# A change to a kernel

A Trainium2 kernel in raw Bass. Each change is traced through the code before it is run; then its result is given, and at the end why.

## The inputs

From the reference program:

~~~python
D_MODEL = 1024
BATCH = 1
SEQ = 1024
DEPTH = 1
GRID_W = 64
D_MIX = D_MODEL
D_CONV = D_MIX // 2
D_ATTN = D_MIX - D_CONV
HEAD_DIM = 64
N_HEADS = D_ATTN // HEAD_DIM
CONV_WIDTH = 31
NA_ROWS = 8
NA_COLS = 16
D_FF = -(-8 * D_MODEL // (3 * 256)) * 256
D_IN = 2 * D_CONV + 3 * D_ATTN
EPS = 1e-6
CHUNK = 64
POOL_WIDTH = D_MODEL // 2
POOL_WINDOWS = (2, 4, 8, 16)
N_POOL_GROUPS = len(POOL_WINDOWS)
POOL_GROUP = POOL_WIDTH // N_POOL_GROUPS
SB_WIDTH = D_MODEL - POOL_WIDTH
SB_HEAD_DIM = 64
SB_HEADS = SB_WIDTH // SB_HEAD_DIM
Q_BLOCK = 128
D_FF_2 = 4 * D_MODEL
PLE_DIM = 256
IN_WIDTH = POOL_WIDTH + 3 * SB_WIDTH
_drawn_inputs = setup_inputs
def setup_inputs(seed=0):
    out = dict(first_inputs(seed))
    for name, value in second_inputs(seed + 1).items():
        if name != "x":
            out[name + "_2"] = value
    return out
def setup_inputs(seed=0):
    import zlib
    import numpy as np
    out = dict(_drawn_inputs(seed))
    spreads = {}
    factors = {'norm1_g': 4.86,
     'q_norm_g': 8.0,
     'k_norm_g': 8.0,
     'rpb': 5.461,
     'dw_bias': 10.656,
     'conv_ln_g': 18.336,
     'conv_ln_b': 17.838,
     'norm2_g': 3.87,
     'pool_scale_2': 21.576,
     'g_ple_2': 19.654,
     'g_mix_pre_2': 8.0,
     'g_sb_2': 8.0,
     'g_mix_post_2': 8.0,
     'g_mlp_pre_2': 8.0,
     'g_mlp_post_2': 8.0}
    for name, (base, spread) in spreads.items():
        noise = np.random.default_rng([zlib.crc32(name.encode()), seed]).standard_normal(out[name].shape)
        drawn = base * np.exp(spread * noise) if base else spread * noise
        out[name] = __import__('jax').numpy.asarray(drawn.astype(out[name].dtype))
    for name, factor in factors.items():
        out[name] = (out[name] * factor).astype(out[name].dtype)
    return out
~~~

## The kernel

This version passes the check below. Parts that the changes do not touch are left out, as marked.

~~~python
import concourse.bass as bass
from concourse import mybir
from contextlib import ExitStack
T = 1024
D = 1024
P = 128
KD = D // P
H2 = T // 2
EPS = 1e-6
GRID_W, ROWS, NA_ROWS, NA_COLS = 64, 16, 8, 16
HEADS, DH = 8, 64
TAPS = 31
PADT = TAPS // 2
FF1, FF2 = 2816, 4096
G = 4
NG1, TAIL = FF1 // P // G, FF1 // P % G
NG2 = FF2 // P // G
MASKED = -1.0e30
WINDOWS = (2, 4, 8, 16)
U_GLU = 0
U_QKV = U_GLU + 8
U_OUT = U_QKV + 12
U_FF = U_OUT + 8
U_TAIL = U_FF + NG1 * 3 * G
U_POOL = U_TAIL + 2 * TAIL + 4
U_QKV2 = U_POOL + 4
U_OUT2 = U_QKV2 + 12
U_MLP = U_OUT2 + 8
U_PLEP = U_MLP + NG2 * 2 * G
U_PLEG = U_PLEP + 4
U_END = U_PLEG + 8
class Chain:
    def __init__(self, eng, sem):
        self.eng, self.sem, self.base, self.local, self.i, self.per = eng, sem, 0, 0, None, 0
    def __call__(self, ins):
        ins.then_inc(self.sem, 1)
        self.local += 1
        return self.local
    def wait(self, mark=None):
        mark = self.local if mark is None else mark
        value = self.base + mark
        self.eng.wait_ge(self.sem, value if self.i is None else self.i * self.per + value)
    def enter(self, i, per):
        self.base, self.local, self.i, self.per = self.base + self.local, 0, i, per
    def leave(self, turns):
        assert self.local == self.per, (self.local, self.per)
        self.base, self.local, self.i = self.base + turns * self.per, 0, None
def key_rows(rp):
    first = [min(max(r - NA_ROWS // 2, 0), ROWS - NA_ROWS) for r in (2 * rp, 2 * rp + 1)]
    return first[0], first[1] + NA_ROWS - first[0]
def sb_tiles():
    out = []
    for h in range(2):
        for half in range(2):
            for b in range(4 * half + 3, -1, -1):
                lo = max(0, b * P - half * H2)
                out.append((h, half, b, lo, H2 - lo))
    return out
GAINS = (("norm1", 8), ("norm2", 8), ("g_mix_pre", 8), ("g_mix_post", 8), ("g_mlp_pre", 8),
         ("g_mlp_post", 8), ("g_ple", 8), ("q_g", 1), ("k_g", 1), ("dw_bias", 4), ("ln_g", 4),
         ("ln_b", 4), ("pool_scale", 4), ("g_sb", 4))
def up32(n):
    return -(-n // 32) * 32
def gains_at():
    at, out = 0, {}
    for name, n in GAINS:
        out[name] = at
        at += n
    return out
def program(nc, x, w_glu, w_qkv, w_out, w_ff, w_ffd, w_tail, w_taild, gains, taps, rpb,
            p_t, w_in2, w_pool, w_out2, w_mlp, w_mlpd, w_plep, w_pleg, out):
    f32, f32r = mybir.dt.float32, mybir.dt.float32r
    ALU, ACT = mybir.AluOpType, mybir.ActivationFunctionType
    ctx = ExitStack()
    with ctx:
        base = 16512
        def at(name, shape, offset, dt=f32):
            return nc.alloc_sbuf_tensor_at(name, shape, dt, offset=base + offset)
        def sem(name):
            return ctx.enter_context(nc.semaphore(name))
        KB32 = 4 * KD * T
        X = at("residual", [P, KD, T], 0)
        INH = at("input_hi", [P, KD, T], KB32, f32r)
        INL = at("input_lo", [P, KD, T], 2 * KB32, f32r)
        QK0 = 3 * KB32
        R2 = 4 * KB32
        W0 = 5 * KB32
        RAW = at("weight_raw", [P, 2, 1024], W0)
        WH = at("weight_hi", [P, 2, 1024], W0 + 8192, f32r)
        WL = at("weight_lo", [P, 2, 1024], W0 + 16384, f32r)
        S0 = W0 + 24576
        RS = at("token_scale", [P, T], S0)
        SQ = at("squares", [P, T], S0 + 4096)
        TA = at("work_a", [P, T], S0 + 8192)
        TB = at("work_b", [P, T], S0 + 12288)
        TC = at("work_c", [P, T], S0 + 16384)
        C0 = S0 + 20480
        IDENT = at("identity", [P, P], C0)
        MEAN = at("mean_all", [P, P], C0 + 512)
        MEANH = at("mean_head", [P, P], C0 + 1024)
        NGAIN = gains.shape[1]
        GN = at("gains_sb", [P, NGAIN], C0 + 1536)
        TP = at("taps_sb", [P, 4, TAPS], C0 + 1536 + up32(4 * NGAIN))
        C1 = C0 + 1536 + up32(4 * NGAIN) + up32(16 * TAPS)
        EPSC = at("eps_col", [P, 2], C1)
        ZERO = at("zero_col", [P, 1], C1 + 64)
        GS = at("qk_gain", [P, 2], C1 + 32)
        UP = at("glu_padded", [P, 4, T + 2 * PADT], 0)
        UW = 4 * (T + 2 * PADT)
        U4 = up32(4 * UW)
        BT = [at(f"bias_table{i}", [P, 16, GRID_W], U4 + 4096 * i) for i in range(2)]
        BI = at("bias_inner", [P, 9, GRID_W], U4 + 8192)
        SB = [at(f"scores{i}", [P, 9 * GRID_W], U4 + 8192 + 2304 * (i + 1)) for i in range(2)]
        ST = at("softmax_stats", [P, 3, 16], U4 + 8192 + 3 * 2304)
        OC = [at(f"attn_out{c}", [P, T], up32(c * UW)) for c in range(4)]
        QH, QL, KH, KL = (at(n, [P, T], QK0 + 4096 * i, f32r)
                          for i, n in enumerate(("q_hi", "q_lo", "k_hi", "k_lo")))
        V = at("v_tokens", [P, 8, P], QK0 + 16384)
        PT = [at(f"probs_t{i}", [P, 5, P], QK0 + 20480 + 2560 * i) for i in range(2)]
        Y = at("conv_out", [P, 4, T], R2)
        NEG = at("masked_tile", [P, T], R2 + 16384)
        HH = at("hidden_hi", [P, G, T], R2, f32r)
        HL = at("hidden_lo", [P, G, T], R2 + 16384, f32r)
        UB = at("pool_u", [P, 4, T], R2)
        OB = [at(f"sb_out{c}", [P, T], QK0 + 16384 + 4096 * c) for c in range(4)]
        V2 = at("v2_tokens", [P, 8, P], R2 + 16384)
        NTRI = at("minus_tri", [P, P], R2 + 20480)
        NONE = at("minus_ones", [P, P], R2 + 20992)
        NMASK = at("diag_masked", [P, P], R2 + 21504)
        KEEP = at("diag_keep", [P, P], R2 + 22016)
        WP = at("w_pool_sb", [P, 4, P], R2 + 22528)
        EX = [at(f"sb_e{i}", [P, H2], R2 + 24576 + 2048 * i) for i in range(2)]
        SP_ = [at(f"sb_softplus{i}", [P, H2], R2 + 28672 + 2048 * i) for i in range(2)]
        RUN = at("sb_running", [P, H2], S0 + 4096)
        AW = at("sb_weights", [P, H2], S0 + 6144)
        MM = at("branch_out", [P, KD, T], QK0)
        PPH = at("ple_in_hi", [P, 2, T], R2, f32r)
        PPL = at("ple_in_lo", [P, 2, T], R2 + 8192, f32r)
        GL = at("gate_lo", [P, KD, T], QK0, f32r)
        EMB = at("embedding", [P, KD, T], KB32)
        PPF = at("ple_in", [P, 2, T], R2 + 16384)
        PS = ctx.enter_context(nc.psum_tensor("ps", [P, 8, H2], f32))
        def bank(b, n=2):
            return PS[:, b:b + n, :].rearrange("p b t -> p (b t)")
        names = """w_loaded0 w_loaded1 w_hi w_split unit_done bank_free consts_ready gains_in x_in0 x_in1 x_in2 x_in3
            split_hi split_lo sq_ready sq_added mean_done ln_exp scale_ready
            glu_sig qk_sq norm_sum qk_y0 qk_scaled qk_hi qk_lo v_tr v_ready
            neg_ready neg_out table_out bt_in0 bt_in1 bi_ready scores_done scores_max probs_done probs_scaled
            pt_done pt_sb pv_done head_done conv_out_done attn_out_done
            ln_in ln_mean ln_cent ln_sq ln_ssq ln_var ln_y0 ln_norm ln_silu mix_hi mix_lo
            aux_free ff_silu ff_h ff_hi ff_lo ff_acc
            act_chain dve_chain pool_chain
            sb_const sb_z sb_abs sb_lse sb_sp sb_cum sb_exp sb_pv sb_o sb_osq sb_osum
            sb_o0 sb_on pool_d pool_y pool_done q2_hi q2_lo v2_tr v2_ready pool_w_in
            post_sq post_y0 post_rs post_x
            ple_p_in ple_hi ple_lo ple_sig ple_out stored""".split()
        s = {n: sem(n) for n in names}
        block = ctx.enter_context(nc.Block())
        pool_, act_, dve_ = nc.gpsimd, nc.scalar, nc.vector
        g_of = gains_at()
        def g(name, k=0):
            return GN[:, g_of[name] + k:g_of[name] + k + 1]
        BD = nc.dram_tensor("bias_tables", [HEADS, P, 16 * GRID_W], f32).ap()
        N_TABLE_DMAS = 2 * (HEADS + NA_COLS - 1)
        @block.sync
        def _(sp):
            def load_unit(u, slot, src, width=1024):
                if not isinstance(u, int) or u >= 2:
                    sp.wait_ge(s["w_split"], u - 1)
                sp.dma_start(RAW[:, slot, 0:width], src).then_inc(s[f"w_loaded{slot}"], 16)
            def load_units(u0, w, n, width=1024):
                with sp.Fori(0, n // 2) as i:
                    for slot in range(2):
                        load_unit(i * 2 + u0 + slot, slot, w[bass.ds(i * 2 + slot, 1), :, :]
                                  .rearrange("u p n -> (u p) n"), width)
# ... lines 176 to 236 left out
        def _(pool):
# ... lines 238 to 252 left out
            pool_.memset(EPSC[:, 1:2], EPS).then_inc(s["consts_ready"], 1)
            def split(u, slot, turn, width=1024):
                pool.wait_ge(s[f"w_loaded{slot}"], turn)
                if not isinstance(u, int) or u >= 2:
                    pool.wait_ge(s["unit_done"], u - 1)
                raw = RAW[:, slot, 0:width]
                pool_.tensor_tensor(WH[:, slot, 0:width], raw, ZERO[:].to_broadcast([P, width]), ALU.add).then_inc(s["w_hi"], 1)
                pool.wait_ge(s["w_hi"], u + 1)
                pool_.tensor_tensor(WL[:, slot, 0:width], raw, WH[:, slot, 0:width].bitcast(f32),
                                    ALU.subtract).then_inc(s["w_split"], 1)
            def splits(u0, n, width=1024):
                with pool.Fori(0, n // 2) as i:
                    for slot in range(2):
                        split(i * 2 + (u0 + slot), slot, i * 16 + 8 * u0 + 16, width)
# ... lines 267 to 288 left out
        def _(pe):
# ... lines 290 to 305 left out
            def mean(mat, src, b, signal):
                for h in range(2):
                    last = mm(PS[:, b + h, :], mat[:], src[:, h * H2:(h + 1) * H2], start=True, stop=True)
                last.then_inc(s[signal], 1)
            def inputs(hi0, lo0):
                def ready(k):
                    pe.wait_ge(s["split_hi"], hi0 + k + 1)
                    pe.wait_ge(s["split_lo"], lo0 + k + 1)
                return ready
# ... lines 315 to 324 left out
            for c in range(4):
# ... lines 326 to 344 left out
                for b in range(8):
                    last = nc.tensor.transpose(PS[:, 4 + b // 4, (b % 4) * P:(b % 4 + 1) * P],
                                               TC[:, b * P:(b + 1) * P], IDENT[:])
                last.then_inc(s["v_tr"], 1)
                pe.wait_ge(s["bank_free"], u + 3)
                def scores(n):
                    h, rp = n // 8, n % 8
                    ks, nk = key_rows(rp)
                    lo = DH * h
                    if n == 0:
                        pe.wait_ge(s["qk_hi"], 2 * c + 2)
                        pe.wait_ge(s["qk_lo"], 2 * c + 2)
                    else:
                        pe.wait_ge(s["scores_max"], 16 * c + n)
                    for q, k_, step in ((QH, KH, 0), (QH, KL, 1), (QL, KH, 2)):
                        for b, w in ((0, 512), (1, nk * GRID_W - 512)):
                            if w:
                                last = mm(PS[:, 2 + b, 0:w], q[lo:lo + DH, rp * P:(rp + 1) * P],
                                          k_[lo:lo + DH, ks * GRID_W + b * 512:ks * GRID_W + b * 512 + w],
                                          start=(step == 0), stop=(step == 2))
                    last.then_inc(s["scores_done"], 1)
                def turn(n):
                    _, nk = key_rows(n % 8)
                    pe.wait_ge(s["probs_scaled"], 16 * c + n + 1)
                    if n:
                        pe.wait_ge(s["pt_sb"], 16 * c + n)
                    else:
                        pe.wait_ge(s["v_ready"], c + 1)
                    for b in range(5 if nk == 9 else 4):
                        w = P if b < 4 else GRID_W
                        last = nc.tensor.transpose(PS[0:w, 4 + b // 4, (b % 4) * P:(b % 4 + 1) * P],
                                                   SB[n % 2][:, b * P:b * P + w], IDENT[:])
                    last.then_inc(s["pt_done"], 1)
                def values(n):
                    h, rp = n // 8, n % 8
                    ks, nk = key_rows(rp)
                    pe.wait_ge(s["pt_sb"], 16 * c + n + 1)
                    if n == 0 and c:
                        pe.wait_ge(s["attn_out_done"], c)
                    nb = 5 if nk == 9 else 4
                    for b in range(nb):
                        w = P if b < 4 else GRID_W
                        last = mm(PS[DH * h:DH * (h + 1), 6 + rp // 4, (rp % 4) * P:(rp % 4 + 1) * P],
                                  V[0:w, ks // 2 + b, DH * h:DH * (h + 1)], PT[n % 2][0:w, b, :],
                                  start=(b == 0), stop=(b == nb - 1), skip_group_check=True)
                    last.then_inc(s["pv_done"], 1)
                scores(0)
                for n in range(16):
                    if n < 15:
                        scores(n + 1)
                    turn(n)
                    if n:
                        values(n - 1)
                values(15)
            pe.wait_ge(s["ln_in"], 1)
            mean(MEAN, TA, 0, "ln_mean")
            pe.wait_ge(s["ln_ssq"], 4)
            mean(MEAN, TA, 2, "ln_var")
            pe.wait_ge(s["aux_free"], 1)
            for j in range(8):
                u = U_OUT + j
                if j >= 4:
                    pe.wait_ge(s["bank_free"], u - 3)
                elif j == 3:
                    pe.wait_ge(s["attn_out_done"], 4)
                def mix_ready(k):
                    pe.wait_ge(s["mix_hi"], k + 1)
                    pe.wait_ge(s["mix_lo"], k + 1)
                unit(u, j % 2, 2 * (j % 4), k_ready=mix_ready if j == 0 else None)
            def scale_sum(squares):
                pe.wait_ge(s["sq_added"], squares)
                mean(MEAN, SQ, 6, "mean_done")
            def scale_left(n):
                pe.wait_ge(s["scale_ready"], n)
            pe.wait_ge(s["bank_free"], U_FF)
            scale_sum(2 * KD)
            def ff_group(i, u0, n_h, up, split0, first=False, ready=None, scale=0):
                for j in range(up * n_h):
                    u = i * (up * G + G) + (u0 + j)
# ... lines 424 to 426 left out
                    else:
                        pe.wait_ge(s["bank_free"], u - 3)
                    if first and j == 3:
                        scale_left(scale)
                    unit(u, j % 2, 2 * (j % 4), k_ready=ready if (first and j == 0) else None)
                for m in range(4):
                    u = i * (up * G + G) + (u0 + up * n_h + m)
                    if up * n_h >= 4 and m < 2:
                        pe.wait_ge(s["bank_free"], u - m - (2 if m == 0 else 0))
                    else:
                        pe.wait_ge(s["bank_free"], u - 1)
                    def hidden(k):
                        pe.wait_ge(s["ff_hi"], i * n_h + (split0 + k + 1))
                        pe.wait_ge(s["ff_lo"], i * n_h + (split0 + k + 1))
# ... lines 441 to 453 left out
            for j in range(4):
# ... lines 455 to 458 left out
                for h in range(2):
                    last = mm(PS[:, 6 + h, :], WP[:, j, :], UB[:, j, h * H2:(h + 1) * H2], start=True, stop=True)
                last.then_inc(s["pool_y"], 1)
            pe.wait_ge(s["pool_done"], 4)
            pe.wait_ge(s["sb_const"], 1)
            tile = 0
            for c in range(4):
                u = U_QKV2 + 3 * c
                pe.wait_ge(s["bank_free"], u - 1)
                if c:
                    pe.wait_ge(s["sb_exp"], tile)
                for j in range(3):
                    pe.wait_ge(s["bank_free"], u + j - 1)
# ... lines 472 to 475 left out
                for b in range(8):
                    last = nc.tensor.transpose(PS[:, 4 + b // 4, (b % 4) * P:(b % 4 + 1) * P],
                                               TC[:, b * P:(b + 1) * P], IDENT[:])
                last.then_inc(s["v2_tr"], 1)
                pe.wait_ge(s["q2_hi"], 2 * c + 2)
                pe.wait_ge(s["q2_lo"], 2 * c + 2)
                pe.wait_ge(s["bank_free"], u + 3)
                tiles = sb_tiles()
                def z_tile(n):
                    h, half, b, lo, w = tiles[n]
                    r = DH * h
                    if n >= 4:
                        pe.wait_ge(s["sb_exp"], c * len(tiles) + n - 3)
                    for q, k_, step in ((QH, KH, 0), (QL, KH, 1), (QH, KL, 2)):
                        last = mm(PS[:, n % 4, lo:], k_[r:r + DH, b * P:(b + 1) * P],
                                  q[r:r + DH, half * H2 + lo:(half + 1) * H2],
                                  start=(step == 0), stop=(step == 2), skip_group_check=True)
                    last.then_inc(s["sb_z"], 1)
                def cum_tile(n):
                    h, half, b, lo, w = tiles[n]
                    diag = b * P >= half * H2
                    pe.wait_ge(s["sb_sp"], c * len(tiles) + n + 1)
                    if diag:
                        mm(PS[:, n % 4, lo:lo + P], IDENT[:], NMASK[:], start=False, stop=False,
                           skip_group_check=True)
                    if b < 4 * half + 3:
                        mm(PS[:, n % 4, lo:], NONE[:], RUN[:, lo:], start=False, stop=False,
                           skip_group_check=True)
                    mm(PS[:, n % 4, lo:], NTRI[:], SP_[n % 2][:, lo:], start=False, stop=True,
                       skip_group_check=True).then_inc(s["sb_cum"], 1)
                def pv_tile(n):
                    h, half, b, lo, w = tiles[n]
                    pe.wait_ge(s["sb_exp"], c * len(tiles) + n + 1)
                    if n == 0:
                        pe.wait_ge(s["v2_ready"], c + 1)
                        if c:
                            pe.wait_ge(s["sb_on"], c)
                    mm(PS[DH * h:DH * (h + 1), 6 + half, lo:], V2[:, b, DH * h:DH * (h + 1)],
                       AW[:, lo:], start=(b == 4 * half + 3), stop=(b == 0),
                       skip_group_check=True).then_inc(s["sb_pv"], 1)
                z_tile(0)
                z_tile(1)
                for n in range(len(tiles)):
                    if n + 2 < len(tiles):
                        z_tile(n + 2)
                    cum_tile(n)
                    if n:
                        pv_tile(n - 1)
                pv_tile(len(tiles) - 1)
                tile += len(tiles)
                pe.wait_ge(s["sb_osq"], c + 1)
                mean(MEANH, TA, 4, "sb_osum")
            for j in range(8):
                u = U_OUT2 + j
                if j >= 4:
                    pe.wait_ge(s["bank_free"], u - 3)
                elif j == 0:
                    pe.wait_ge(s["sb_exp"], tile)
                elif j == 2:
                    pe.wait_ge(s["sb_on"], 4)
                def mix_ready(k):
                    pe.wait_ge(s["mix_hi"], 8 + k + 1)
                    pe.wait_ge(s["mix_lo"], 8 + k + 1)
# ... lines 539 to 549 left out
                def p_ready(k):
                    pe.wait_ge(s["ple_hi"], k + 1)
                    pe.wait_ge(s["ple_lo"], k + 1)
# ... lines 553 to 566 left out
        def _(act):
            chain = Chain(act, s["act_chain"])
            copy = lambda out, in_, scale=1.0: act_.activation(out, in_, ACT.Copy, scale=scale)
            lnexp = "natural_log_exp_and_others"
            sq_count = [0]
            def square(src, dst):
                n = sq_count[0]
                if n >= 2:
                    act.wait_ge(s["sq_added"], n - 1)
                act_.activation(dst, src, ACT.Square).then_inc(s["sq_ready"], 1)
                sq_count[0] += 1
            def first_guess(ps, dst, wait, value, signal, scale=1.0):
                act.wait_ge(s[wait], value)
                act_.preload_act_table_set(lnexp)
                chain(act_.activation(dst, ps, ACT.Ln, bias=EPSC[:, 0:1], scale=scale))
                chain.wait()
                act_.activation(dst, dst, ACT.Exp, scale=-0.5).then_inc(s[signal], 1)
            def hi(k, src, gain):
                act_.activation(INH[:, k, :], src, ACT.Identity, scale=gain).then_inc(s["split_hi"], 1)
            act.wait_ge(s["gains_in"], 32)
            act.wait_ge(s["consts_ready"], 1)
# ... lines 588 to 615 left out
            for c in range(4):
                act.wait_ge(s["bank_free"], 2 * c + 1)
                act_.activation(TB[:], TA[:], ACT.Sigmoid).then_inc(s["glu_sig"], 1)
                if c == 1:
                    bias_windows()
            for c in range(4):
                for j, t in ((0, TA), (1, TB)):
                    act.wait_ge(s["bank_free"], U_QKV + 3 * c + j + 1)
                    if c or j:
                        act.wait_ge(s["qk_scaled"], 2 * c + j)
                    act_.activation(SQ[:], t[:], ACT.Square).then_inc(s["qk_sq"], 1)
                    first_guess(bank(4), SQ[:], "norm_sum", 2 * c + j + 1, "qk_y0")
                    act.wait_ge(s["qk_scaled"], 2 * c + j + 1)
# ... lines 629 to 638 left out
                    def exps(m):
                        wm = key_rows(m % 8)[1] * GRID_W
                        act.wait_ge(s["scores_max"], 16 * c + m + 1)
                        act_.activation(SB[m % 2][:, 0:wm], SB[m % 2][:, 0:wm], ACT.Exp, scale=-1.0,
                                        bias=ST[:, 0, m:m + 1], accum_out=ST[:, 1, m:m + 1])\
                            .then_inc(s["probs_done"], 1)
# ... lines 645 to 658 left out
            for c in range(4):
                act.wait_ge(s["ln_cent"], c + 1)
                if c >= 2:
                    act.wait_ge(s["ln_ssq"], c - 1)
                act_.activation((TB, TC)[c % 2][:], Y[:, c, :], ACT.Square).then_inc(s["ln_sq"], 1)
            first_guess(bank(2), RS[:], "ln_var", 1, "ln_y0", scale=2.0)
            def mix_hi(k, src):
                copy(INH[:, k, :], src).then_inc(s["mix_hi"], 1)
# ... lines 667 to 676 left out
            def squares_of(u0, signal="bank_free"):
                for k in range(KD):
                    act.wait_ge(s[signal], u0 + k + 1)
                    square(X[:, k, :], (TA, TB)[k % 2][:])
            def next_input(name, u_done, wait=None):
                act.wait_ge(s["unit_done"], u_done)
                for k in range(KD):
                    if wait:
                        wait(k)
                    hi(k, X[:, k, :], g(name, k))
# ... lines 687 to 689 left out
            def ff_hi(i, u0, n_h, up, h0):
                for n in range(n_h):
                    act.wait_ge(s["bank_free"], i * (up * G + G) + (u0 + up * n + 1))
                    if up == 2:
                        act_.activation(TB[:], TA[:], ACT.Silu).then_inc(s["ff_silu"], 1)
                    else:
                        act_.activation(TB[:], TA[:], ACT.Square).then_inc(s["ff_silu"], 1)
                    if up == 2:
                        act.wait_ge(s["ff_h"], i * n_h + (h0 + n + 1))
# ... lines 699 to 707 left out
            def two_chunks(u0, name):
                for m in range(4):
                    act.wait_ge(s["bank_free"], u0 + m + 1)
                    for k in (2 * m, 2 * m + 1):
                        square(X[:, k, :], (TA, TB)[k % 2][:])
                        hi(k, X[:, k, :], g(name, k))
            two_chunks(U_TAIL + 2 * TAIL, "g_mix_pre")
            first_guess(bank(6), RS[:], "mean_done", 3, "ln_exp")
            act_.preload_act_table_set(lnexp)
            tiles = sb_tiles()
            for c in range(4):
                for j in range(2):
                    act.wait_ge(s["bank_free"], U_QKV2 + 3 * c + j + 1)
                    if c:
                        act.wait_ge(s["sb_z"], c * len(tiles))
                    copy((QH, KH)[j][:], (TA, TB)[j][:]).then_inc(s["q2_hi"], 1)
                act.wait_ge(s["v2_tr"], c + 1)
                if c:
                    act.wait_ge(s["sb_pv"], c * len(tiles))
                copy(V2[:, :, :].rearrange("p b d -> p (b d)"), bank(4)).then_inc(s["v2_ready"], 1)
                def lse(n):
                    h, half, b, lo, w = tiles[n]
                    act.wait_ge(s["sb_z"], c * len(tiles) + n + 1)
                    if n >= 2:
                        act.wait_ge(s["sb_sp"], c * len(tiles) + n - 1)
                    e = EX[n % 2][:, lo:]
                    chain(act_.activation(e, PS[:, n % 4, lo:], ACT.Abs))
                    chain.wait()
                    chain(act_.activation(e, e, ACT.Exp, scale=-1.0))
                    chain.wait()
                    act_.activation(e, e, ACT.Ln, bias=1.0).then_inc(s["sb_lse"], 1)
                lse(0)
                for n in range(len(tiles)):
                    h, half, b, lo, w = tiles[n]
                    if n + 1 < len(tiles):
                        lse(n + 1)
                    act.wait_ge(s["sb_cum"], c * len(tiles) + n + 1)
                    if n:
                        act.wait_ge(s["sb_pv"], c * len(tiles) + n)
                    act_.activation(AW[:, lo:], PS[:, n % 4, lo:], ACT.Exp).then_inc(s["sb_exp"], 1)
                act.wait_ge(s["sb_pv"], (c + 1) * len(tiles))
                chain(copy(OB[c][:], bank(6)))
                chain.wait()
                act_.activation(TA[:], OB[c][:], ACT.Square).then_inc(s["sb_osq"], 1)
                first_guess(bank(4), TB[:], "sb_osum", c + 1, "sb_o0")
            for c in range(4):
                if c == 0:
                    act.wait_ge(s["unit_done"], U_OUT2)
                    act.wait_ge(s["pool_done"], 4)
                mix_hi(c, UB[:, c, :])
            for c in range(4):
                act.wait_ge(s["sb_on"], c + 1)
                mix_hi(4 + c, OB[c][:])
            for k in range(KD):
                act.wait_ge(s["bank_free"], U_OUT2 + k + 1)
                square(MM[:, k, :], (TA, TB)[k % 2][:])
            first_guess(bank(6), RS[:], "mean_done", 4, "ln_exp")
            def after_residual(x0, name):
                for k in range(KD):
                    act.wait_ge(s["post_x"], x0 + k + 1)
                    square(X[:, k, :], (TA, TB)[k % 2][:])
                    hi(k, X[:, k, :], g(name, k))
# ... lines 770 to 786 left out
            for k in range(KD):
                act.wait_ge(s["bank_free"], U_PLEG + k + 1)
                act_.activation((TA, TB)[k % 2][:], (TA, TB)[k % 2][:], ACT.Sigmoid).then_inc(s["ple_sig"], 1)
        @block.vector
        def _(dve):
            chain = Chain(dve, s["dve_chain"])
            stt, tt, ts = dve_.scalar_tensor_tensor, dve_.tensor_tensor, dve_.tensor_scalar
            added = [0]
            def add_square():
                n = added[0]
                dve.wait_ge(s["sq_ready"], n + 1)
                if n % KD:
                    dve.wait_ge(s["sq_added"], n)
                t = (TA, TB)[n % 2]
                if n % KD == 0:
                    dve_.tensor_copy(SQ[:], t[:]).then_inc(s["sq_added"], 1)
                else:
                    tt(SQ[:], SQ[:], t[:], ALU.add).then_inc(s["sq_added"], 1)
                added[0] += 1
            def refine(ps, y0, scale=1.0):
                chain(stt(ps, ps, EPS / scale, y0, ALU.add, ALU.mult))
                chain.wait()
                chain(stt(ps, ps, -0.5 * scale, y0, ALU.mult, ALU.mult))
                chain.wait()
                return stt(y0, ps, 1.5, y0, ALU.add, ALU.mult)
            def lo(k, src, gain=1.0):
                stt(INL[:, k, :], src, gain, INH[:, k, :].bitcast(f32), ALU.mult, ALU.subtract)\
                    .then_inc(s["split_lo"], 1)
            def scale_from(n):
                dve.wait_ge(s["ln_exp"], n)
                refine(bank(6), RS[:]).then_inc(s["scale_ready"], 1)
                dve.wait_ge(s["scale_ready"], n)
# ... lines 819 to 825 left out
            for c in range(4):
                dve.wait_ge(s["unit_done"], 2 * c + 1)
                if c:
                    dve.wait_ge(s["glu_sig"], c)
                tt(TA[:], bank(4 * (c % 2)), RS[:], ALU.mult).then_inc(s["bank_free"], 1)
                dve.wait_ge(s["bank_free"], 2 * c + 1)
                dve.wait_ge(s["unit_done"], 2 * c + 2)
                tt(TC[:], bank(4 * (c % 2) + 2), RS[:], ALU.mult).then_inc(s["bank_free"], 1)
                dve.wait_ge(s["bank_free"], 2 * c + 2)
                dve.wait_ge(s["glu_sig"], c + 1)
# ... lines 836 to 839 left out
            def conv(c, first, last):
                for t in range(first, last):
                    src = UP[:, c, t:t + T]
                    if t == 0:
                        ins = ts(Y[:, c, :], src, TP[:, c, 0:1], g("dw_bias", c), ALU.mult, ALU.add)
                    else:
                        ins = stt(Y[:, c, :], src, TP[:, c, t:t + 1], Y[:, c, :], ALU.mult, ALU.add)
                    if t == TAPS - 1:
                        ins.then_inc(s["conv_out_done"], 1)
                        dve.wait_ge(s["conv_out_done"], c + 1)
                    else:
                        chain(ins)
                        chain.wait()
            for c in range(4):
                u = U_QKV + 3 * c
                def evac(j, t):
                    dve.wait_ge(s["unit_done"], u + j + 1)
                    tt(t[:], bank(2 * ((u + j) % 2)), RS[:], ALU.mult).then_inc(s["bank_free"], 1)
                    dve.wait_ge(s["bank_free"], u + j + 1)
                def normed(j, t):
                    dve.wait_ge(s["qk_y0"], 2 * c + j + 1)
                    chain(refine(bank(4), SQ[:]))
                    chain.wait()
                    stt(t[:], t[:], GS[:, j:j + 1], SQ[:], ALU.mult, ALU.mult).then_inc(s["qk_scaled"], 1)
                    dve.wait_ge(s["qk_scaled"], 2 * c + j + 1)
                    dve.wait_ge(s["qk_hi"], 2 * c + j + 1)
                    hi_ = (QH, KH)[j][:].bitcast(f32)
                    tt((QL, KL)[j][:], t[:], hi_, ALU.subtract).then_inc(s["qk_lo"], 1)
                def probs(m):
                    w = key_rows(m % 8)[1] * GRID_W
                    dve.wait_ge(s["probs_done"], 16 * c + m + 1)
                    chain(dve_.reciprocal(ST[:, 2, m:m + 1], ST[:, 1, m:m + 1]))
                    chain.wait()
                    ts(SB[m % 2][:, 0:w], SB[m % 2][:, 0:w], ST[:, 2, m:m + 1], None, ALU.mult)\
                        .then_inc(s["probs_scaled"], 1)
# ... lines 875 to 882 left out
                normed(1, TB)
                for n in range(16):
                    h, rp = 2 * c + n // 8, n % 8
                    ks, nk = key_rows(rp)
                    w = nk * GRID_W
                    if rp == 0:
                        dve.wait_ge(s[f"bt_in{h % 2}"], 16 * (h // 2 + 1))
                        chain(dve_.tensor_copy(BI[:], BT[h % 2][:, 3:12, :]))
                        chain.wait()
                        chain(dve_.memset(BI[0:GRID_W, 8, :], MASKED))
                        chain(dve_.memset(BI[GRID_W:P, 0, :], MASKED))
                        chain.wait()
                    first = ks - 2 * rp + NA_ROWS - 1
                    bias = BI[:] if nk == 9 else BT[h % 2][:, first:first + nk, :]
                    dve.wait_ge(s["scores_done"], 16 * c + n + 1)
                    if n >= 2:
                        dve.wait_ge(s["pt_done"], 16 * c + n - 1)
                    dve_.tensor_tensor_reduce(
                        out=SB[n % 2][:, 0:w], in0=bank(2)[:, 0:w], in1=bias.rearrange("p r c -> p (r c)"),
                        scale=-1.0, scalar=3.0e38, op0=ALU.add, op1=ALU.min,
                        accum_out=ST[:, 0, n:n + 1]).then_inc(s["scores_max"], 1)
                    if n:
                        probs(n - 1)
                    conv(c, 11 + n, 12 + n)
                probs(15)
                conv(c, 27, TAPS)
            chain(tt(TA[:], Y[:, 0, :], Y[:, 1, :], ALU.add))
            chain.wait()
            chain(tt(TA[:], TA[:], Y[:, 2, :], ALU.add))
            chain.wait()
            tt(TA[:], TA[:], Y[:, 3, :], ALU.add).then_inc(s["ln_in"], 1)
            dve.wait_ge(s["ln_mean"], 1)
            for c in range(4):
                stt(Y[:, c, :], bank(0), -2.0, Y[:, c, :], ALU.mult, ALU.add).then_inc(s["ln_cent"], 1)
            for c in range(4):
                dve.wait_ge(s["ln_sq"], c + 1)
                t = (TB, TC)[c % 2]
                if c == 0:
                    dve_.tensor_copy(TA[:], t[:]).then_inc(s["ln_ssq"], 1)
                else:
                    dve.wait_ge(s["ln_ssq"], c)
                    tt(TA[:], TA[:], t[:], ALU.add).then_inc(s["ln_ssq"], 1)
            dve.wait_ge(s["ln_y0"], 1)
            refine(bank(2), RS[:], scale=2.0).then_inc(s["aux_free"], 1)
            dve.wait_ge(s["aux_free"], 1)
            for c in range(4):
                tt(Y[:, c, :], Y[:, c, :], RS[:], ALU.mult).then_inc(s["ln_norm"], 1)
            def mix_lo(k, src, n0):
                dve.wait_ge(s["mix_hi"], n0 + k + 1)
                tt(INL[:, k, :], src, INH[:, k, :].bitcast(f32), ALU.subtract).then_inc(s["mix_lo"], 1)
            for k in range(KD):
                mix_lo(k, Y[:, k, :] if k < 4 else OC[k - 4][:], 0)
            for k in range(KD):
                dve.wait_ge(s["unit_done"], U_OUT + k + 1)
                dve.wait_ge(s[f"x_in{k // 2}"], 32)
                tt(X[:, k, :], bank(2 * (k % 4)), X[:, k, :], ALU.add).then_inc(s["bank_free"], 1)
                if k:
                    add_square()
            add_square()
            for k in range(KD):
                dve.wait_ge(s["split_hi"], KD + k + 1)
                lo(k, X[:, k, :], g("norm2", k))
            scale_from(2)
            def ff_lo(i, u0, n_h, up, h0, target, ff_first=False, after=None):
                per = up * G + G
                for n in range(n_h):
                    b = 4 * (n % 2) if up == 2 else 2 * (n % 4)
                    dve.wait_ge(s["unit_done"], i * per + (u0 + up * n + 1))
                    if not (ff_first and n == 0):
                        dve.wait_ge(s["ff_silu"], i * n_h + (h0 + n))
                        dve.wait_ge(s["ff_lo"], i * n_h + (h0 + n))
                    if up == 2:
                        tt(TA[:], bank(b), RS[:], ALU.mult).then_inc(s["bank_free"], 1)
                        dve.wait_ge(s["bank_free"], i * per + (u0 + up * n + 1))
                        dve.wait_ge(s["unit_done"], i * per + (u0 + up * n + 2))
                        tt(TC[:], bank(b + 2), RS[:], ALU.mult).then_inc(s["bank_free"], 1)
                        dve.wait_ge(s["bank_free"], i * per + (u0 + up * n + 2))
                        dve.wait_ge(s["ff_silu"], i * n_h + (h0 + n + 1))
                        tt(TC[:], TC[:], TB[:], ALU.mult).then_inc(s["ff_h"], 1)
                        dve.wait_ge(s["ff_h"], i * n_h + (h0 + n + 1))
                        src = TC
# ... lines 964 to 968 left out
                    dve.wait_ge(s["ff_hi"], i * n_h + (h0 + n + 1))
                    tt(HL[:, n, :], src[:], HH[:, n, :].bitcast(f32), ALU.subtract).then_inc(s["ff_lo"], 1)
                for m in range(4):
                    dve.wait_ge(s["unit_done"], i * per + (u0 + up * n_h + m + 1))
                    for c in range(2):
# ... lines 974 to 977 left out
                        else:
                            ins = tt(dst, src, dst, ALU.add)
                        if c == 0:
                            ins.then_inc(s["ff_acc"], 1)
                        else:
                            ins.then_inc(s["bank_free"], 1)
            def tail_lo():
                for m in range(4):
                    for k in (2 * m, 2 * m + 1):
                        add_square()
                        dve.wait_ge(s["split_hi"], 2 * KD + k + 1)
                        lo(k, X[:, k, :], g("g_mix_pre", k))
            ff_lo(0, U_FF, G, 2, 0, X, ff_first=True)
            with dve.Fori(1, NG1) as i:
# ... lines 992 to 999 left out
            for j in range(4):
                dve.wait_ge(s["unit_done"], U_POOL + j + 1)
                tt(UB[:, j, :], bank(2 * (j % 4)), RS[:], ALU.mult).then_inc(s["bank_free"], 1)
                dve.wait_ge(s["bank_free"], U_POOL + j + 1)
            for j, w in enumerate(WINDOWS):
                src, bufs, step = UB[:, j, :], [TA[:], TB[:]], 1
                while step < w:
                    dst = bufs[0]
                    chain(dve_.tensor_copy(dst[:, 0:step], src[:, 0:step]))
                    chain(tt(dst[:, step:], src[:, step:], src[:, 0:T - step], ALU.add))
                    chain.wait()
                    src, bufs, step = dst, bufs[::-1], 2 * step
# ... lines 1012 to 1016 left out
            for j in range(4):
                dve.wait_ge(s["pool_y"], j + 1)
                ts(UB[:, j, :], bank(6), g("pool_scale", j), None, ALU.mult).then_inc(s["pool_done"], 1)
            tiles = sb_tiles()
            for c in range(4):
                u = U_QKV2 + 3 * c
                def evac2(j, t):
                    dve.wait_ge(s["unit_done"], u + j + 1)
                    stt(t[:], bank(2 * ((u + j) % 2)), DH ** -0.5 if j == 0 else 1.0, RS[:],
                        ALU.mult, ALU.mult).then_inc(s["bank_free"], 1)
                    dve.wait_ge(s["bank_free"], u + j + 1)
                for j in range(2):
                    evac2(j, (TA, TB)[j])
                    dve.wait_ge(s["q2_hi"], 2 * c + j + 1)
                    tt((QL, KL)[j][:], (TA, TB)[j][:], (QH, KH)[j][:].bitcast(f32), ALU.subtract)\
                        .then_inc(s["q2_lo"], 1)
                evac2(2, TC)
                dve.wait_ge(s["q2_lo"], 2 * c + 2)
                for n in range(len(tiles)):
                    h, half, b, l0, w = tiles[n]
                    N = c * len(tiles) + n
                    sp_ = SP_[n % 2]
                    dve.wait_ge(s["sb_lse"], N + 1)
                    if n >= 2:
                        dve.wait_ge(s["sb_cum"], N - 1)
                    if b < 4 * half + 3:
                        dve.wait_ge(s["sb_cum"], N)
                        top, pl = tiles[n - 1][2] == 4 * half + 3, tiles[n - 1][3]
                        before = SP_[(n - 1) % 2][:, pl:]
                        if top:
                            chain(dve_.memset(RUN[:, 0:pl], 0.0))
                            chain(dve_.tensor_copy(RUN[:, pl:], before))
                        else:
                            chain(tt(RUN[:, pl:], RUN[:, pl:], before, ALU.add))
                        chain.wait()
                    softplus = stt(sp_[:, l0:], PS[:, n % 4, l0:], 0.0, EX[n % 2][:, l0:], ALU.max, ALU.add)
                    if b * P >= half * H2:
                        chain(softplus)
                        chain.wait()
                        softplus = tt(sp_[:, l0:l0 + P], sp_[:, l0:l0 + P], KEEP[:], ALU.mult)
                    softplus.then_inc(s["sb_sp"], 1)
                    dve.wait_ge(s["sb_sp"], N + 1)
                dve.wait_ge(s["sb_o0"], c + 1)
                chain(refine(bank(4), TB[:]))
                chain.wait()
                stt(OB[c][:], OB[c][:], g("g_sb", c), TB[:], ALU.mult, ALU.mult).then_inc(s["sb_on"], 1)
                dve.wait_ge(s["sb_on"], c + 1)
            for k in range(KD):
                mix_lo(k, UB[:, k, :] if k < 4 else OB[k - 4][:], 8)
            dve.wait_ge(s["mix_lo"], 16)
            for k in range(KD):
                dve.wait_ge(s["unit_done"], U_OUT2 + k + 1)
                dve_.tensor_copy(MM[:, k, :], bank(2 * (k % 4))).then_inc(s["bank_free"], 1)
                if k:
                    add_square()
            add_square()
            def residual(name):
                for k in range(KD):
                    chain(stt(MM[:, k, :], MM[:, k, :], g(name, k), RS[:], ALU.mult, ALU.mult))
                    chain.wait()
                    tt(X[:, k, :], X[:, k, :], MM[:, k, :], ALU.add).then_inc(s["post_x"], 1)
            scale_from(4)
            residual("g_mix_post")
            for k in range(KD):
                add_square()
                dve.wait_ge(s["split_hi"], 3 * KD + k + 1)
                lo(k, X[:, k, :], g("g_mlp_pre", k))
            scale_from(5)
            h0 = NG1 * G + TAIL
# ... lines 1086 to 1090 left out
            for k in range(2):
                dve.wait_ge(s["ple_hi"], k + 1)
                tt(PPL[:, k, :], PPF[:, k, :], PPH[:, k, :].bitcast(f32), ALU.subtract).then_inc(s["ple_lo"], 1)
            for m in range(4):
                dve.wait_ge(s["unit_done"], U_PLEP + m + 1)
                chain(dve_.tensor_copy(EMB[:, 2 * m, :], bank(4 * (m % 2))))
                dve_.tensor_copy(EMB[:, 2 * m + 1, :], bank(4 * (m % 2) + 2)).then_inc(s["bank_free"], 1)
                for k in range(2):
                    add_square()
            scale_from(6)
            residual("g_mlp_post")
            for k in range(KD):
                dve.wait_ge(s["split_hi"], 4 * KD + k + 1)
                tt(GL[:, k, :], X[:, k, :], INL[:, k, :].bitcast(f32), ALU.subtract).then_inc(s["split_lo"], 1)
            for k in range(KD):
                add_square()
            scale_from(7)
            for k in range(KD):
# ... lines 1109 to 1112 left out
                if k == 0:
                    dve.wait_ge(s["sq_added"], 7 * KD)
                dve_.tensor_copy(t[:], bank(2 * (k % 4))).then_inc(s["bank_free"], 1)
                dve.wait_ge(s["bank_free"], U_PLEG + k + 1)
                chain(stt(EMB[:, k, :], EMB[:, k, :], g("g_ple", k), RS[:], ALU.mult, ALU.mult))
# ... lines 1118 to 1120 left out
                chain.wait()
                tt(X[:, k, :], X[:, k, :], t[:], ALU.add).then_inc(s["ple_out"], 1)
def units(w, k_chunks, cols):
    k, n = w.shape
    w = w.reshape(k // (P * k_chunks), k_chunks, P, n // cols, cols)
    return w.transpose(0, 3, 2, 1, 4).reshape(-1, P, k_chunks * cols)
def columns(*vectors):
    import numpy as np
    return np.concatenate([v.reshape(-1, P).T for v in vectors], axis=1)
def kernel(x, norm1_g, w_in, q_norm_g, k_norm_g, rpb, dw_kernel, dw_bias, conv_ln_g, conv_ln_b, w_out,
# ... lines 1131 to 1136 left out
    def interleave(*ws):
        return np.stack(ws, axis=1).reshape(-1, *ws[0].shape[1:])
    def chunks(a):
        return a.T.reshape(-1, P, T).transpose(1, 0, 2)
# ... lines 1141 to 1170 left out
    for name, a in arrays.items():
        arrays[name] = a = np.ascontiguousarray(a)
        aps[name] = nc.dram_tensor(name, a.shape, mybir.dt.from_np(a.dtype), kind="ExternalInput").ap()
    aps["out"] = nc.dram_tensor("out", (P, KD, T), mybir.dt.float32, kind="ExternalOutput").ap()
# ... lines 1175 to 1179 left out
~~~

## The check

Each version is built for the chip and then run in the instruction-level simulator with its race detector on. The run must end, and the outputs must be finite and agree with the reference within bounds. A version can fail by a data race, a semaphore race, a deadlock, NaN or inf, wrong values, a read of memory that it has not written, or a refusal by the build. The simulator fills memory that was never written with NaN and refuses most reads of bytes that still belong to an earlier tile. The race detector takes semaphore waits and drains, with what follows from them, as order. Queue order serves between TensorE's matmuls and transposes, except in the row-tile case below; on another engine it does not order a compute instruction's write after an earlier compute instruction's read, whatever the distance. It also counts as data races, when nothing orders them, two engines on one PSUM bank and 32-partition quadrant, reads included; two matmuls from different row tiles of one tiling mode into one bank and quadrant; and two Pool instructions in which different Q7 cores both read or both write the same 16 partitions, the cores being counted from each operand's start partition. A wait on an engine's compute instruction covers its earlier compute instructions. Most reads of SBUF or PSUM bytes last written under another tensor's name are refused, padding included.

## Change 1, to the kernel above

~~~diff
--- before.py
+++ after.py
@@ -131,8 +131,8 @@
         WP = at("w_pool_sb", [P, 4, P], R2 + 22528)
         EX = [at(f"sb_e{i}", [P, H2], R2 + 24576 + 2048 * i) for i in range(2)]
         SP_ = [at(f"sb_softplus{i}", [P, H2], R2 + 28672 + 2048 * i) for i in range(2)]
-        RUN = at("sb_running", [P, H2], S0 + 4096)
-        AW = at("sb_weights", [P, H2], S0 + 6144)
+        RUN = [at(f"sb_running{i}", [P, H2], o) for i, o in enumerate((S0 + 4096, R2 + 22528))]
+        AW = [at("sb_weights0", [P, H2], S0 + 6144), TA[:, 0:H2]]
         MM = at("branch_out", [P, KD, T], QK0)
         PPH = at("ple_in_hi", [P, 2, T], R2, f32r)
         PPL = at("ple_in_lo", [P, 2, T], R2 + 8192, f32r)
@@ -392,9 +392,9 @@
                 for n in range(16):
                     if n < 15:
                         scores(n + 1)
-                    turn(n)
                     if n:
                         values(n - 1)
+                    turn(n)
                 values(15)
             pe.wait_ge(s["ln_in"], 1)
             mean(MEAN, TA, 0, "ln_mean")
@@ -499,7 +499,7 @@
                         mm(PS[:, n % 4, lo:lo + P], IDENT[:], NMASK[:], start=False, stop=False,
                            skip_group_check=True)
                     if b < 4 * half + 3:
-                        mm(PS[:, n % 4, lo:], NONE[:], RUN[:, lo:], start=False, stop=False,
+                        mm(PS[:, n % 4, lo:], NONE[:], RUN[n % 2][:, lo:], start=False, stop=False,
                            skip_group_check=True)
                     mm(PS[:, n % 4, lo:], NTRI[:], SP_[n % 2][:, lo:], start=False, stop=True,
                        skip_group_check=True).then_inc(s["sb_cum"], 1)
@@ -511,7 +511,7 @@
                         if c:
                             pe.wait_ge(s["sb_on"], c)
                     mm(PS[DH * h:DH * (h + 1), 6 + half, lo:], V2[:, b, DH * h:DH * (h + 1)],
-                       AW[:, lo:], start=(b == 4 * half + 3), stop=(b == 0),
+                       AW[n % 2][:, lo:], start=(b == 4 * half + 3), stop=(b == 0),
                        skip_group_check=True).then_inc(s["sb_pv"], 1)
                 z_tile(0)
                 z_tile(1)
@@ -742,9 +742,9 @@
                     if n + 1 < len(tiles):
                         lse(n + 1)
                     act.wait_ge(s["sb_cum"], c * len(tiles) + n + 1)
-                    if n:
-                        act.wait_ge(s["sb_pv"], c * len(tiles) + n)
-                    act_.activation(AW[:, lo:], PS[:, n % 4, lo:], ACT.Exp).then_inc(s["sb_exp"], 1)
+                    if n >= 2:
+                        act.wait_ge(s["sb_pv"], c * len(tiles) + n - 1)
+                    act_.activation(AW[n % 2][:, lo:], PS[:, n % 4, lo:], ACT.Exp).then_inc(s["sb_exp"], 1)
                 act.wait_ge(s["sb_pv"], (c + 1) * len(tiles))
                 chain(copy(OB[c][:], bank(6)))
                 chain.wait()
@@ -901,10 +901,8 @@
                         out=SB[n % 2][:, 0:w], in0=bank(2)[:, 0:w], in1=bias.rearrange("p r c -> p (r c)"),
                         scale=-1.0, scalar=3.0e38, op0=ALU.add, op1=ALU.min,
                         accum_out=ST[:, 0, n:n + 1]).then_inc(s["scores_max"], 1)
-                    if n:
-                        probs(n - 1)
                     conv(c, 11 + n, 12 + n)
-                probs(15)
+                    probs(n)
                 conv(c, 27, TAPS)
             chain(tt(TA[:], Y[:, 0, :], Y[:, 1, :], ALU.add))
             chain.wait()
@@ -1040,14 +1038,17 @@
                     if n >= 2:
                         dve.wait_ge(s["sb_cum"], N - 1)
                     if b < 4 * half + 3:
-                        dve.wait_ge(s["sb_cum"], N)
                         top, pl = tiles[n - 1][2] == 4 * half + 3, tiles[n - 1][3]
                         before = SP_[(n - 1) % 2][:, pl:]
+                        run, run0 = RUN[n % 2], RUN[(n - 1) % 2]
+                        if top and pl:
+                            chain(dve_.memset(run[:, l0:pl], 0.0))
+                        elif pl > l0:
+                            chain(dve_.tensor_copy(run[:, l0:pl], run0[:, l0:pl]))
                         if top:
-                            chain(dve_.memset(RUN[:, 0:pl], 0.0))
-                            chain(dve_.tensor_copy(RUN[:, pl:], before))
+                            chain(dve_.tensor_copy(run[:, pl:], before))
                         else:
-                            chain(tt(RUN[:, pl:], RUN[:, pl:], before, ALU.add))
+                            chain(tt(run[:, pl:], run0[:, pl:], before, ALU.add))
                         chain.wait()
                     softplus = stt(sp_[:, l0:], PS[:, n % 4, l0:], 0.0, EX[n % 2][:, l0:], ALU.max, ALU.add)
                     if b * P >= half * H2:
~~~

### Trace

1. Hunks in order.
 - Allocation: RUN becomes two 2048-byte tensors, `sb_running0` at S0+4096 and `sb_running1` at R2+22528. AW becomes `sb_weights0` plus the slice `TA[:, 0:H2]`.
 - PE attention loop: `values(n - 1)` moves ahead of `turn(n)` (banks 6-7 against banks 4-5; pt_sb, pt_done, pv_done).
 - `cum_tile` reads RUN[n % 2]; `pv_tile` reads AW[n % 2].
 - ACT: the sb_pv wait before the final Exp is loosened by one tile, and the output alternates between the AW buffers.
 - DVE attention loop: `probs(n)` follows `conv` in the same turn instead of `probs(n - 1)` before it; the trailing `probs(15)` goes.
 - DVE sb loop: `dve.wait_ge(s["sb_cum"], N)` is removed, and a new fill of `run[:, l0:pl]` is added from memset or from `run0`.

2. Attention reorder, PE and DVE: can it deadlock? Take c=0.
 - n=0: PE runs scores(0), scores(1). scores(1) waits scores_max 1, given by the DVE reduce of n=0. turn(0) waits probs_scaled 1, given by probs(0), which waits probs_done 1 from exps(0); that waits only scores_max 1.
 - n=1: DVE's reduce needs scores_done 2, already issued ahead of turn(0), and no pt_done. On PE, scores(2) waits scores_max 2. values(0) waits pt_sb 1, the copy after turn(0), which was issued earlier. turn(1) needs probs_scaled 2.
 - n=8: DVE's reduce needs scores_done 9 (issued in PE turn 7) and pt_done 7 (turn(6)).
 - n=15: values(14), turn(15), values(15); probs(15) now runs within the loop.
 The ACT copy order lies in lines 645-658, left out. The printed waits form no cycle by themselves.

3. Attention reorder, hazards. Is SB[n % 2] rewritten too early? The reduce for n waits pt_done 16c+n-1, so turn(n-2) has finished reading. probs(n) writes SB[n % 2] after probs_done n+1. turn(n) reads it after probs_scaled n+1. BI is rewritten at n=8 after the reduce of n=7 read it; between them stands conv(c, 18, 19) with its `chain.wait()`, a wait on a later DVE instruction, which covers the reduce. turn(n) still waits pt_sb 16c+n before overwriting banks 4-5. values(n-1) reads PT[(n-1) % 2], whose rewriting copy is for n+1, and that depends on turn(n+1), issued later on PE. No fault is printed here.

4. AW[1] = TA[:, 0:H2]. Does DVE or ACT still need TA when tile 1's Exp writes it? TA is written by evac2(0), read by the ACT copy to QH and by the DVE subtract to QL. PE waits q2_lo 2c+2 before any z_tile, and the Exp waits sb_cum, so both reads are over. At the end ACT waits sb_pv (c+1)*24 before Square writes TA. DVE's next evac2(0) follows sb_o0 c+1, which follows sb_osum, so PE's mean has read TA. The name is work_a throughout, and SBUF fp32 is legal for both engines.

5. The sb_pv wait: at n=2 it is 24c+1, so pv(0) is done and AW[0] is free; at n=23 it is 24c+22, so pv(21) is done and AW[1] is free. pv_tile(n) reads exactly the `[lo:]` that the Exp wrote. z_tile(n) still waits sb_exp n-3, that is, Exp of n-4. This part holds.

6. Removed wait sb_cum N. The wait left is sb_cum N-1 for n >= 2, so cum(n-2), the last reader of RUN[n % 2] and SP_[n % 2], is done. The overlap with cum(n-1) is read against read on `before` and `run0`. At n=1 no sb_cum wait applies: in c=0, RUN[1] takes WP's bytes, R2+22528 to R2+24576, where EX begins. PE's WP matmuls are complete once DVE passes pool_y 4. For c >= 1 the last reader, cum(23), precedes sb_o0. Order is sound.

7. Contents: is every column of `run[:, l0:]` written before it is read? Tiles of h=0, half=0 are b=3,2,1,0 with lo=384,256,128,0.
 - n=0: b=3, no RUN.
 - n=1: b=2, l0=256. `tiles[0][2] == 3` gives top true, pl=384. run=RUN[1]. `memset(run[:, l0:pl], 0.0)` writes columns 256-383; the copy of `before` writes 384-511. cum(1) reads 256 onward, covered. Columns 0-255 of `sb_running1` stay unwritten.
 - n=2: b=1, l0=128. `tiles[1][2]` is 2, so top is false; pl=256. run=RUN[0], run0=RUN[1]. The branch `elif pl > l0` holds (256 > 128), so `dve_.tensor_copy(run[:, l0:pl], run0[:, l0:pl])` reads RUN[1] columns 128-255.

8. Who wrote those bytes as `sb_running1`? In c=0, nobody: n=1 was the first write and began at column 256. Columns 128-255 lie at R2+22528+512 to +1024, inside `w_pool_sb`, whose second block the pool matmul read as WP[:, 1, :]. The bytes were last written under another tensor's name. The old code avoided this with `memset(RUN[:, 0:pl], 0.0)`, which zeroed 0-383 in one buffer that every later tile extended. The new memset stops at l0, and the copy assumes that `run0` is valid below its own start.

9. Further trips. n=3: b=0, l0=0, pl=128; run0=RUN[0] was written from 128 only, so columns 0-127 are read while they last held `squares` data. At half=1, n=4 is the top tile b=7 with lo=384; n=5 and n=6 repeat n=1 and n=2 for b=6 and b=5. By then both buffers hold earlier contents, so even without a name check the sums would be stale rather than zero. From b=3 down in half=1, lo stays 0 and the fill is skipped. In n=2 the stale columns would enter cum(2) through `NONE` and spoil the weights.

10. Weighing. The reorders and loosened waits close against pt_done, sb_cum and sb_pv as printed. The fill from `run0` fails on any schedule at c=0, n=2, the first time the elif is taken. It is a read of bytes still belonging to `w_pool_sb`, met before any output can be compared. Wrong values would be the second form, were the read allowed. The forecast is a refused read on DVE in the second attention's first group.

Verdict before the run: it reads memory that it has not written, or goes out of bounds (chance of passing: 3 in 100).

### Result

The version read memory that it had not written, or went out of bounds.

~~~text
RuntimeError: Attempt to read data for sbuf tensor sb_running1_106 (id: 63) accessed memory that's potentially conflicting with
  - w_pool_sb_100 (line 78, 
~~~

## Trying a fix

Steps 7 and 8 found this: `sb_running1` (id 63) is RUN[1], and `w_pool_sb` names the bytes under its unwritten columns 128-255; the message is cut after "line 78,". Columns `l0:pl` carry no earlier softplus, so every such fill must be zero; step 9's n=3 read closes likewise.

~~~diff
--- before.py
+++ after.py
@@ -1042,8 +1042,6 @@
                         before = SP_[(n - 1) % 2][:, pl:]
                         run, run0 = RUN[n % 2], RUN[(n - 1) % 2]
-                        if top and pl:
+                        if pl > l0:
                             chain(dve_.memset(run[:, l0:pl], 0.0))
-                        elif pl > l0:
-                            chain(dve_.tensor_copy(run[:, l0:pl], run0[:, l0:pl]))
                         if top:
                             chain(dve_.tensor_copy(run[:, pl:], before))
~~~

Zeros enter columns `l0:pl` and the sum enters `pl:`, where `run0` is valid because the previous tile began at `pl`. The memset overwrites the buffer that cum(n-2) read, covered by `sb_cum` N-1, and `chain.wait()` still closes both writes. The chain takes no more increments than before. The remaining risk is a race in the TA buffer that the refused read hid; the printed waits appear to order it. Chance of passing: 90 in 100.

The patched version passed the check.

The run confirms that the refused read is gone and that the reorders, second buffers and loosened waits hold together under the check; no hunk was tested alone, and the patched version was not run on a chip. The patch cures the fault: it fills `l0:pl` with the zeros that the sum needs. It drops only the copy from `run0`; no overlap is given up.

## Why change 1 failed

The rule comes from the check's text: most reads of SBUF or PSUM bytes last written under another tensor's name are refused. Before the change, `memset(RUN[:, 0:pl], 0.0)` zeroed columns 0-383 of a single buffer, which later tiles extended.

A chip would meet the fault too: it would copy pool weights into RUN[0], and cum(2) multiplies `RUN[n % 2][:, lo:]` by `NONE`, so by the code those columns get wrong sums (not run).

The trace in hindsight. The trace's forecast was right, and steps 7 and 8 decided it. Step 3 is false in "after the reduce of n=7 read it": rp=7 gives key_rows (8, 8), so nk is 8 and that reduce reads `BT`. nk is 9 only at rp 2 to 5, so the last reader of `BI` before n=8 is n=5, and the chain waits after it cover it all the more. Step 6 is false in calling cum(n-2) "the last reader of RUN[n % 2] and SP_[n % 2]": where turn n-1 extends the sum, DVE itself reads both there, as `run0` and `before`. The `chain.wait()` of that turn orders those reads before the new writes, so the conclusion stands. Step 2 rested partly on left-out ACT lines. The patched version keeps the reorders, the second buffers and the loosened waits, which settles those doubts for the simulator only.

To carry over. When one running buffer that was written in full at its start is split into two alternating ones, check for each turn which columns of the other buffer were written under its own name, and for the current sum, before any instruction reads them, especially where the range grows downward.
